# A change to a kernel

A Trainium2 kernel in Tile. Each change is traced through the code before it is run; then its result is given, and at the end why.

## The inputs

From the reference program:

~~~python
D_MODEL = 1024
BATCH = 1
SEQ = 256
DEPTH = 1
PLE_DIM = 256
EPS = 1e-6
SSD_HEADS = 16
SSD_HEAD_DIM = 64
SSD_INNER = SSD_HEADS * SSD_HEAD_DIM
SSD_GROUPS = 2
SSD_STATE = 64
SSD_CONV = 4
SSD_CHUNK = 128
SSD_CONV_CH = SSD_INNER + 2 * SSD_GROUPS * SSD_STATE
ATT_HEADS = 16
ATT_HEAD_DIM = 64
ATT_INNER = ATT_HEADS * ATT_HEAD_DIM
MOBA_BLOCK = 256
MOBA_TOPK = 3
MOBA_QCHUNK = 16
ROPE_THETA = 10000.0
IN_SPLITS = (SSD_INNER, SSD_CONV_CH, SSD_HEADS, ATT_INNER, ATT_INNER, ATT_INNER, D_MODEL, D_MODEL)
IN_WIDTH = 7440
N_GROUPS = 4
EXPERTS_PER_GROUP = 8
TOPK_IN_GROUP = 2
D_EXPERT = 256
HY_WIDTH = 512
HY_ORDER = 2
SHORT_CONV = 3
FILTER_EMB = 33
FILTER_HIDDEN = 64
DECAY_TARGET = 1e-2
FAST_DECAY = 0.3
SLOW_DECAY = 1.5
MIN_DECAY = math.log(DECAY_TARGET) / SLOW_DECAY
MAX_DECAY = math.log(DECAY_TARGET) / FAST_DECAY
MLA_HEADS = 8
QK_NOPE = 64
QK_ROPE = 32
QK_DIM = QK_NOPE + QK_ROPE
V_DIM = 64
Q_LORA = 384
KV_LORA = 256
ATTN_WIDTH = MLA_HEADS * V_DIM
def setup_inputs(seed=0):
    out = dict(first_inputs(seed))
    for name, value in second_inputs(seed + 1).items():
        if name != "x":
            out[name + "_2"] = value
    return out
def setup_inputs(seed=0):
    import zlib
    import numpy as np
    out = dict(_drawn_inputs(seed))
    spreads = {}
    factors = {'b_router_group': 8.0,
     'b_router_expert': 3.567,
     'ple_norm_w': 6.897,
     'g_norm_2': 8.0,
     'b_gate_2': 8.0,
     'b_short_2': 8.0,
     'b_f1_2': 8.0,
     'freq_1_2': 8.0,
     'b_f2_2': 8.0,
     'freq_2_2': 8.0,
     'hy_bias_2': 3.079,
     'g_cq_2': 64.0,
     'g_ckv_2': 64.0,
     'g_qn_2': 64.0,
     'g_kn_2': 64.0}
    for name, (base, spread) in spreads.items():
        noise = np.random.default_rng([zlib.crc32(name.encode()), seed]).standard_normal(out[name].shape)
        drawn = base * np.exp(spread * noise) if base else spread * noise
        out[name] = __import__('jax').numpy.asarray(drawn.astype(out[name].dtype))
    for name, factor in factors.items():
        out[name] = (out[name] * factor).astype(out[name].dtype)
    return out
~~~

## The kernel

This version passes the check below. Parts that the changes do not touch are left out, as marked.

~~~python
import math
from contextlib import ExitStack, nullcontext
import numpy as np
import concourse.bass as bass
import concourse.tile as tile
from concourse import mybir
from concourse._compat import with_exitstack
F32 = mybir.dt.float32
F32R = mybir.dt.float32r
BF16 = mybir.dt.bfloat16
I32 = mybir.dt.int32
AF = mybir.ActivationFunctionType
OP = mybir.AluOpType
AX = mybir.AxisListType
PSUM = bass.MemoryType.PSUM
P = 128
NT = 2
T = 256
D = 1024
KD = 8
# ... lines 21 to 23 left out
NQ = 8
# ... lines 25 to 34 left out
NHA = 3
YB = 9
PLO = "ao0B ao1A gh2A gh2B ho1A ho1B hy1B hy2A hy2B hy4B hy5B low0A low1A low2A pg0A pg0B pg1B uq0B uq1A wo1A wo1B wo3A za0A za0B za1A za1B"
# ... lines 38 to 43 left out
WQ = {(1, 0, 0): 10}
PHI = ""
# ... lines 46 to 51 left out
NHC = 4
# ... lines 53 to 96 left out
        self.tiles, self.n = tiles, n
# ... lines 98 to 106 left out
def tile_two_blocks(ctx: ExitStack, tc: tile.TileContext, a: dict, tap=None, upto="all"):
    nc = tc.nc
    V, S, G, PE, SP = nc.vector, nc.scalar, nc.gpsimd, nc.tensor, nc.sync
    SH = G
    tap = tap or (lambda name, ap: None)
    def pool(stack, name, bufs=1, **k):
# ... lines 113 to 115 left out
    ring = pool(ctx, "ring", NR)
    ps = pool(ctx, "ps", 1, space=PSUM)
    def mm(out, lhsT, rhs, start, stop, **k):
        return PE.matmul(out=out, lhsT=lhsT, rhs=rhs, start=start, stop=stop, **k)
    def hp(tag):
        return tc.high_priority(HPD[tag]) if tag in HPD else nullcontext()
    def follow(i):
        return tc.keep_in_program_order(i)
    def act(out, in_, func, **k):
        return S.activation(out=out, in_=in_, func=func, **k)
    def tt(out, in0, in1, op):
        return V.tensor_tensor(out=out, in0=in0, in1=in1, op=op)
# ... lines 128 to 133 left out
        return V.scalar_tensor_tensor(out=out, in0=in0, scalar=s, in1=in1, op0=op0, op1=op1)
    def gs(out, in0, s1, op0, s2, op1):
        return G.tensor_scalar(out=out, in0=in0, scalar1=s1, scalar2=s2, op0=op0, op1=op1)
    def psum(tag, shape, name):
        tag = PTG.get(name, tag)
        return ps.tile(shape, F32, tag=tag, bufs={"mm": 2, "sc": 4, "tr": 2}[tag], name=name)
    xpool = pool(ctx, "xpool")
    x_t = xpool.tile([P, NT, D], F32, tag="x", name="x_t")
# ... lines 142 to 145 left out
    ident = cst[:, 0:128]
# ... lines 147 to 160 left out
    ones = const.tile([P, P], F32, name="ones")
# ... lines 162 to 166 left out
    def to_split(src, hi, lo):
        act(hi, src, AF.Copy)
        tt(lo, src, hi.bitcast(F32), OP.subtract)
    class Split:
        def __init__(self, hl, srcs, kt, n, load=None, pool_lo=(), pool_hi=(), first=False):
            self.kp = min(kt, max(1, HW // n))
            self.parts = []
            for i, k in enumerate(range(0, kt, self.kp)):
# ... lines 175 to 180 left out
                hi = hl.tile([P, m, n], F32R, tag="wsh", name="wsh")
                lo = hl.tile([P, m, n], F32R, tag="wsl", name="wsl")
# ... lines 183 to 194 left out
        def hi(self, k, c0, c1):
            return self.parts[k // self.kp][0][:, k % self.kp, c0:c1]
        def lo(self, k, c0, c1):
# ... lines 198 to 224 left out
    def tm_tile(out, w, x, t, c0, c1, kn=KD, ks=None):
        xh, xl = x
        tsl = slice(t * P, (t + 1) * P)
        for k in ks or range(kn):
            wh, wl = w.hi(k, c0, c1), w.lo(k, c0, c1)
            for i, (l, r) in enumerate(((xh, wh), (xh, wl), (xl, wh))):
                mm(out, l[:, k, tsl], r, k + i == 0, k == kn - 1 and i == 2)
    def tm_halves(out, w, x, halves=(0, 1)):
        for n in halves:
            for t in range(NT):
                for k in range(4 * n, 4 * n + 4):
                    wh, wl = w.hi(k, 0, T), w.lo(k, 0, T)
                    for i, (l, r) in enumerate(((x[0], wh), (x[0], wl), (x[1], wh))):
                        mm(out[:, t, :], l[:, k, t * P : (t + 1) * P], r, k + t + i == 0, k == KD - 1 and t == 1 and i == 2,
                           skip_group_check=True)
    def tm_pair(out, w, x, c0, c1, late=(6, 7)):
        xh, xl = x
        order = [[k for k in range(KD) if k not in late], list(late)]
        for n, ks in enumerate(order):
# ... lines 244 to 269 left out
    def transposed_pair(src, wname, hi, lo, k, tag="tr"):
# ... lines 271 to 278 left out
    def transposed(src, wname, hi, lo, tag="tr"):
# ... lines 280 to 287 left out
        V.tensor_reduce(out=ss, in_=parts, axis=AX.X, op=OP.add)
# ... lines 289 to 299 left out
    def eload(i, after=None):
# ... lines 301 to 311 left out
    def quad_weights(q):
        while len(loaded) < 24 * q + 24:
            loaded.append(eload(len(loaded)))
        w = loaded[24 * q : 24 * q + 24]
        return w[:16], w[16:]
    with ExitStack() as pa:
        hl = pool(pa, "ahl", NHA)
# ... lines 319 to 335 left out
        ones_b = ones.bitcast(BF16)[:, 0:P]
# ... lines 337 to 341 left out
        for i in range(2):
            v0.append(ring.tile([P, 4, 260], F32, tag="w", name="w"))
# ... lines 344 to 349 left out
        for t in range(NT):
            xs = [x_t[:, t, hf * 512 : hf * 512 + 512] for hf in range(2)]
# ... lines 352 to 398 left out
        for j in range(5):
            p = proj(h, "pxbc")
            with hp(f"cv{j}"):
# ... lines 402 to 404 left out
                for c in range(2):
# ... lines 406 to 410 left out
                    th = s1("th")
# ... lines 412 to 416 left out
            if j == 0:
# ... lines 418 to 428 left out
                ang, args = s2("ang")[:, 0, :], s2("args")
# ... lines 430 to 447 left out
        follow(V.tensor_copy(id_b, ident))
        msl_b = mid.tile([P, 2, P], BF16, name="msl_b")
        V.tensor_copy(msl_b, mask_sl.rearrange("p (o l) -> p o l", o=1).broadcast_to([P, 2, P]))
# ... lines 451 to 453 left out
        with hp("dt"):
            tt(dtr.rearrange("p t (a b) -> p t a b", a=4), vdt[:, :, :, 256:260],
               rc("dt_bias").rearrange("p (o a b) -> p o a b", o=1, a=4).broadcast_to([P, NT, 4, 4]), OP.add)
# ... lines 457 to 471 left out
            stt(da, dt, -1.0, ae.rearrange("p (o h) -> p o h", o=1).broadcast_to([P, NT, 16]), OP.mult, OP.mult)
        xdt = b8("xdt", [P, NT, D])
        for t in range(NT):
            for k in range(0, KD, 4):
                p = psum("tr", [P, 4, P], "pxt")
                for j in range(4):
                    PE.transpose(p[:, j, :], xf[:, k + j, t * P : (t + 1) * P], ident)
                with hp("xd"):
                    tt(xdt[:, t, k * P : (k + 4) * P].rearrange("p (h d) -> p h d", d=64),
                       p.rearrange("p j (e d) -> p (j e) d", d=64),
                       dt[:, t, 2 * k : 2 * k + 8].rearrange("p (h o) -> p h o", o=1).broadcast_to([P, 8, 64]),
                       OP.mult)
        cb = mid.tile([P, 2, 3, P], F32, name="cb")
        for g in range(2):
            p = psum("tr", [P, 3, P], "pcb")
# ... lines 487 to 490 left out
            act(cb[:, g, :, :], p, AF.Copy)
# ... lines 492 to 497 left out
        def z_chunk(j):
            p = proj(h, "pz")
            with hp(f"z{j}"):
                th = s2("thz")
                act(th, p, AF.Tanh, scale=0.5)
                stt(zs[:, 2 * j : 2 * j + 2, :], th, 1.0, p, OP.add, OP.mult)
        def ssd_group(j):
            g = j // 2
            L = mid.tile([P, 4, 3, P], F32, tag="t6", name="L", bufs=2)
            for hq in range(2):
                r = psum("sc", [P, 2, NT, P], "pr")
                mm(r[:, :, 0, :], id_b, msl_b, True, False, skip_group_check=True)
                for e in range(2):
                    hd = 4 * j + 2 * hq + e
                    mm(r[:, e], hsel[0:48, hd : hd + 1].broadcast_to([48, P]), arow[0:48], False, False,
                       skip_group_check=True)
# ... lines 514 to 518 left out
                mm(r[:, :, 1, :], id_b, msl_b, False, True, skip_group_check=True)
# ... lines 520 to 522 left out
            for hq in range(2):
                i = 2 * j + hq
                with hp(f"lc{j}"):
                    Lf = L[:, 2 * hq : 2 * hq + 2].rearrange("p h b l -> p h (b l)")
                    tt(Lf, Lf, cb[:, g, :, :].rearrange("p (o b) l -> p o (b l)", o=1).broadcast_to([P, 2, 3 * P]), OP.mult)
                py = psum("tr", [P, T], "py")
                for e in range(2):
                    e4 = 2 * hq + e
                    hd = 4 * j + e4
                    o = py[64 * e : 64 * e + 64, :]
                    mm(o, xdt[:, 0, hd * 64 : hd * 64 + 64], L[:, e4, 0:2, :], True, False)
                    mm(o[:, P:], xdt[:, 1, hd * 64 : hd * 64 + 64], L[:, e4, 2, :], False, True)
                with hp(f"ye{j}"):
                    yt = s1("yt")
                    stt(yt, xf[:, i, :], vc("d_skip", i), py, OP.mult, OP.add)
                    stt(zs[:, i, :], yt, 0.5, zs[:, i, :], OP.mult, OP.mult)
        y = lt("yh", "yh"), lt("yl", "yl")
        def ssd_norm(g):
            sl = slice(4 * g, 4 * g + 4)
            with hp(f"sq{g}"):
                sq = mid.tile([P, 4, T], F32, tag="t6", name="sq", bufs=2)
                act(sq, zs[:, sl, :], AF.Square)
                sqs = s1("sqs")
                V.tensor_reduce(out=sqs, in_=sq.rearrange("p i l -> p l i"), axis=AX.X, op=OP.add)
            p = psum("tr", [P, 2], "pss")
            for t in range(NT):
                mm(p[:, t : t + 1], sqs[:, t * P : (t + 1) * P], ones[:, 0:1], True, True)
            with hp(f"rr{g}"):
# ... lines 551 to 554 left out
                for t in range(NT):
                    ts(dg[:, t, :], ident, rr[:, t : t + 1], OP.mult)
            rs = psum("tr", [P, T], "prs")
            mm(rs, ones, dg.rearrange("p t l -> p (t l)"), True, True)
            with hp(f"yn{g}"):
                for i in range(4 * g, 4 * g + 4):
                    stt(zs[:, i, :], zs[:, i, :], vc("ssd_norm_w", i), rs, OP.mult, OP.mult)
                    to_split(zs[:, i, :], y[0][:, i, :], y[1][:, i, :])
        at = lt("ath", "ath"), lt("atl", "atl")
        def attn_group(i, q, k, steps):
            pss = [psum("sc", [P, 3, P], f"psc{e}") for e in range(4)]
            for t in range(NT):
                for e in range(4):
                    r = slice(64 * (e // 2), 64 * (e // 2) + 64)
# ... lines 569 to 593 left out
            for hq in range(2):
                po = psum("tr", [P, T], "po")
                pts = []
                for e in range(2):
                    ptp = psum("sc", [P, 3, P], "ptp")
                    for b in range(3):
                        PE.transpose(ptp[:, b, :], pt[:, 2 * hq + e, b, :], ident)
                    pT = rope_p.tile([P, 3, P], F32, tag="pT", name="pT", bufs=2)
                    with hp(f"pT{i}"):
                        if e == 0:
                            act(pT, ptp, AF.Copy)
                        else:
                            V.tensor_copy(pT, ptp)
                    pts.append(pT)
                for e in range(2):
                    hs = slice(64 * (2 * hq + e), 64 * (2 * hq + e) + 64)
# ... lines 610 to 613 left out
                with hp(f"as{i}"):
                    to_split(po, at[0][:, r, :], at[1][:, r, :])
        def rope(p, tag):
            A, Bm = s2("rA"), s2("rB")
            tt(A, p, cos_t.rearrange("p (o l) -> p o l", o=1).broadcast_to([P, 2, T]), OP.mult)
            tt(Bm, p, sin_t.rearrange("p (o l) -> p o l", o=1).broadcast_to([P, 2, T]), OP.mult)
            r = rope_p.tile([P, 2, T], F32, tag="uq", name=tag + "r", bufs=2)
            tt(r, A[:, 0:1, :].broadcast_to([P, 2, T]), Bm[:, 1:2, :].broadcast_to([P, 2, T]), OP.subtract)
# ... lines 622 to 625 left out
        def prefetch(n, after=None):
            for _ in range(min(n, NE9 + 3 * NE2 + NK + NE3 - len(loaded))):
                loaded.append(eload(len(loaded), after))
# ... lines 629 to 634 left out
        def gate_then(p):
            tg = late.tile([P, 2, T], F32, tag="tg", name="tg", bufs=2)
            act(tg, p, AF.Tanh, scale=0.5)
            gates.append(tg)
        advance(proj_steps(h, "pq", q_then), 99)
        pac = psum("tr", [P, 2, 32], "pac")
        follow(mm(pac[:, 0, :], tri, da.rearrange("p t h -> p (t h)"), True, True))
        mm(pac[:, 1, 0:16], ones, da[:, 0, :], True, True)
# ... lines 643 to 646 left out
        pat = psum("tr", [P, NT, P], "pat")
# ... lines 648 to 650 left out
        act(arow[0:48], pat[0:48], AF.Copy)
        tt(arow[32:48], pat[32:48], arow[32:48].bitcast(F32), OP.subtract)
        hsel = small.tile([P, 16], F32R, name="hsel")
        follow(V.tensor_copy(hsel[0:32], ident[0:32, 0:16]))
        follow(V.tensor_copy(hsel[32:48], ident[32:48, 32:48]))
# ... lines 656 to 658 left out
        for i in range(4):
# ... lines 660 to 663 left out
            for o in ORD[i]:
# ... lines 665 to 668 left out
                else:
                    attn_group(i, q, k, proj_steps(h, "pq", q_then) if i < 3 else proj_steps(h, "pg", gate_then))
# ... lines 671 to 679 left out
        def gate():
            if not gates:
                gate_then(proj(h, "pg"))
            return gates.pop()
# ... lines 684 to 692 left out
        for j in range(4):
            sl = slice(2 * j, 2 * j + 2)
# ... lines 695 to 699 left out
            with hp(f"so{j}"):
                stt(tg, tg, 1.0, p, OP.add, OP.mult)
                tt(m1[:, sl, :], m1[:, sl, :], tg, OP.add)
                to_split(m1[:, sl, :], m[0][:, sl, :], m[1][:, sl, :])
# ... lines 704 to 707 left out
        def x1_chunk(j):
            sl = slice(j * T, (j + 1) * T)
            p = psum("tr", [P, 2, T], "pxm")
            for i in range(2):
                for t in range(NT):
                    k = 2 * j + i
                    PE.transpose(p[:, i, t * P : (t + 1) * P], x_t[:, t, k * P : (k + 1) * P], ident)
            act(xj[:, 0, :], x_t[:, 0, sl], AF.Square, accum_out=ssx[:, 0, j : j + 1])
            V.tensor_tensor_reduce(xj[:, 1, :], x_t[:, 1, sl], x_t[:, 1, sl], 1.0, 0.0, OP.mult, OP.add,
                                   ssx[:, 1, j : j + 1])
            hw = late.tile([P, 2, T], F32, tag="tg", bufs=2, name="hw")
            for i in range(2):
                k = 2 * j + i
                ts(hw[:, i, :], p[:, i, :], vc("moe_norm_w", k), OP.mult)
                for t in range(NT):
                    mm(plg[:, t, :], hw[:, i, t * P : (t + 1) * P], wr[:, k, :], k == 0 and t == 0, k == KD - 1,
                       skip_group_check=True)
        for j in range(4):
# ... lines 726 to 729 left out
                tm_halves(p, w, m, (n,))
                if n == 0 and j > 0:
                    with hp(f"xc{j}"):
                        x1_chunk(j - 1)
            sl = slice(j * T, (j + 1) * T)
            with hp(f"xo{j}"):
                for t in range(NT):
                    stt(x_t[:, t, sl], p[:, t, :], 0.5, x_t[:, t, sl], OP.mult, OP.add)
        x1_chunk(3)
        tap("x1", x_t)
    if upto == "A":
        return
    with ExitStack() as pm:
        erp["er1"] = er1 = pool(pm, "er1", NE1)
        mo = pool(pm, "mo")
# ... lines 745 to 767 stand in the diff
        for t in R:
            stt(lg[:, t, :], plg[:, t, :], rstd[:, t : t + 1], rc("b_router"), OP.mult, OP.add)
        for t in R:
            V.tensor_reduce(out=gm[:, t], in_=lg[:, t, 0:4], axis=AX.X, op=OP.max)
        for t in R:
            stt(gq[:, t], lg[:, t, 0:4], gm[:, t], desc4, OP.is_equal, OP.mult)
        for t in R:
            V.tensor_reduce(out=gqm[:, t], in_=gq[:, t], axis=AX.X, op=OP.max)
        for t in R:
            ts(goh[:, t, :, 0], gq[:, t], gqm[:, t], OP.is_equal)
        for t in R:
            tt(pr[:, t], lg[:, t, 4:36].rearrange("p (g e) -> p g e", g=4), bc(goh[:, t], 8), OP.mult)
        for t in R:
            V.tensor_reduce(out=es[:, t], in_=pr[:, t].rearrange("p g e -> p e g"), axis=AX.X, op=OP.add)
        es_o = [es[:, t].rearrange("p (o e) -> p o e", o=1).broadcast_to([P, 8, 8]) for t in R]
        es_i = [bc(es[:, t].rearrange("p (e o) -> p e o", o=1), 8) for t in R]
        for t in R:
            tt(eq[:, t], es_o[t], es_i[t], OP.is_equal)
        for t in R:
            tt(beat[:, t, :, 0:8], es_o[t], es_i[t], OP.is_gt)
        for t in R:
            tt(beat[:, t, :, 8:16], eq[:, t], low8, OP.mult)
# ... lines 790 to 793 left out
        for t in R:
            tt(asg[:, t], bc(goh[:, t], 8), a8[:, t].broadcast_to([P, 4, 8]), OP.mult)
        keep_warm(W1)
        prk = psum("tr", [P, 3, 32], "prk")
        mm(prk[:, 0, :], stri_b, asgf[:, 0, :], True, True)
        mm(prk[:, 1, :], stri_b, asgf[:, 1, :], True, False)
        mm(prk[:, 1, :], ones_b, asgf[:, 0, :], False, True)
        mm(prk[:, 2, :], ones_b, asgf[:, 0, :], True, False)
        mm(prk[:, 2, :], ones_b, asgf[:, 1, :], False, True)
        pos = st("pos", 32)
        stt(pos, prk[:, 0:2, :], 1.0, asgf, OP.add, OP.mult)
        ohs = {}
        def make_oh(q):
            es_ = slice(4 * q, 4 * q + 4)
            oh = mo.tile([P, NT, 4, CAP], F32, tag="oh", bufs=2, name="oh")
            for t in range(NT):
                tt(oh[:, t], bc(pos[:, t, es_].rearrange("p (e o) -> p e o", o=1), CAP),
                   iota1.rearrange("p (o s) -> p o s", o=1).broadcast_to([P, 4, CAP]), OP.is_equal)
            ohs[q] = oh.rearrange("p t e s -> p t (e s)")
        cnt = mo.tile([P, 1], F32, name="cnt")
        cnti = mo.tile([P, 1], I32, name="cnti")
        comb = st("comb", NQ, 5)
        comb4 = comb[:, :, :, 0:4]
        def combine_weights():
            gd, gw, ex, w1, w2 = st("gd", 4), st("gw", 1), st("ex", 1), st("w1", 1), st("w2", 1)
            tt(gd, lg[:, :, 0:4], bc(gm, 4), OP.subtract)
            act(gd, gd, AF.Exp)
            V.tensor_reduce(out=gw, in_=gd, axis=AX.X, op=OP.add)
            V.reciprocal(gw, gw)
            oh12, tv, vv = st("oh12", 2, 8), st("tv", 2, 8), st("vv", 2, 1)
            for i in range(2):
                ts(oh12[:, :, i, :], rk, float(i), OP.is_equal)
                tt(tv[:, :, i, :], oh12[:, :, i, :], es, OP.mult)
            V.tensor_reduce(out=vv, in_=tv, axis=AX.X, op=OP.add)
            tt(ex, vv[:, :, 1, :], vv[:, :, 0, :], OP.subtract)
            act(ex, ex, AF.Exp)
            ts(w1, ex, 1.0, OP.add)
            V.reciprocal(w1, w1)
            tt(w1, w1, gw, OP.mult)
            tt(w2, w1, ex, OP.mult)
            ew = st("ew", 1, 8)
            tt(oh12[:, :, 0, :], oh12[:, :, 0, :], bc(w1, 8), OP.mult)
            tt(oh12[:, :, 1, :], oh12[:, :, 1, :], bc(w2, 8), OP.mult)
            tt(ew[:, :, 0, :], oh12[:, :, 0, :], oh12[:, :, 1, :], OP.add)
            for t in R:
                tt(comb4[:, t].rearrange("p (g e) b -> p g e b", g=4), bc(goh[:, t], 8).rearrange("p g (e b) -> p g e b", b=4),
                   ew[:, t].broadcast_to([P, 4, 8]).rearrange("p g (e b) -> p g e b", b=4), OP.mult)
                V.tensor_copy(comb[:, t, :, 4:5], rstd[:, t : t + 1].rearrange("p (q o) -> p q o", q=1).broadcast_to([P, NQ, 1]))
            V.tensor_reduce(out=cnt, in_=prk[:, 2, :], axis=AX.X, op=OP.max)
            V.tensor_copy(cnti, cnt)
        acc = [psum("sc", [P, 512], f"acc{i}") for i in range(4)]
        xe = mo.tile([P, KD, P], F32, name="xe")
        filler = None
        def fill():
# ... lines 848 to 929 stand in the diff
        er3s.close()
        erp["er1b"] = pool(pm, "er1b", NE3)
        quad(2)
        er2s.close()
        er9s.close()
        ftabs = pool(ctx, "ftabs", side="right")
        sK = ftabs.tile([P, 2, 2, 512], F32, name="sK")
        sL = ftabs.tile([P, 2, 2, 512], F32, name="sL")
        ftab = ftabs.tile([P, 4, P], F32R, name="fth"), ftabs.tile([P, 4, P], F32R, name="ftl")
        with ExitStack() as pf:
            ft = pool(pf, "ft")
            fw = ft.tile([P, 2433], F32, name="fw")
            SP.dma_start(fw[0:65, :], a["w_filt"])
            delta = ft.tile([1, 512], F32, name="delta")
            SP.dma_start(delta, a["delta"])
            raw_f = ft.tile([P, 4, P], F32, name="raw_f")
            SP.dma_start(raw_f, a["dft_f"])
            dec = ft.tile([P, 3, 512], F32, name="dec")
# ... lines 948 to 954 stand in the diff
                sin_reduced(hx[0:64, :], r, t_, k_)
                return hx
            def filters():
                h1 = layer(w1f, zT, 0)
                to_split(raw_f, *ftab)
                yield
                h2 = layer(w2f, h1[0:64, :], 1)
                V.memset(h2[64:65, :], 0.0)
# ... lines 963 to 969 stand in the diff
                for o in range(2):
                    parts = []
                    for side in (((0, 0, 0), (1, P, 2)), ((0, P + 1, 1), (1, 0, 0))):
                        ks = []
# ... lines 974 to 980 stand in the diff
                        for op in (OP.add, OP.subtract):
                            kc = ft.tile([P, 512], F32, tag="kc", bufs=2, name="kc")
                            tt(kc, ks[0], ks[1], op)
                            parts.append([ft.tile([P, 512], F32R, tag="k" + n, bufs=4, name="k" + n) for n in "hl"])
                            to_split(kc, *parts[-1])
                        yield
                    for i in range(2):
                        pg_ = []
# ... lines 989 to 995 stand in the diff
                        tt(sK[:, o, i, :], sK[:, o, i, :], pg_[1], OP.add)
                        yield
            quad(3)
            filler = filters()
            quad(4)
            quad(5)
            quad(6)
            for _ in filler:
                pass
            filler = None
        tap("sK", sK)
        tap("sL", sL)
        ctabs = ExitStack()
        ctab = pool(ctabs, "ctab", side="right")
        ple = ctab.tile([P, NT, D], F32, name="ple")
        fnw = ctab.tile([P, D], F32, name="fnw")
        with ExitStack() as pp:
            pt_ = pool(pp, "pp")
            phl = pool(pp, "phl", 2)
            pT = pt_.tile([P, 2, T], F32, name="pT_")
            G.dma_start(pT, a["p"])
            def load_ple(i):
                raw = pt_.tile([P, 1, D], F32, name=f"raw_ple{i}")
                G.dma_start(raw, a["w_ple"][:, i : i + 1, :])
                return raw
            pp_ = pt_.tile([P, 2, T], F32R, name="pph"), pt_.tile([P, 2, T], F32R, name="ppl")
            wraw = [load_ple(i) for i in range(2)]
            def ple_product():
                to_split(pT, *pp_)
                wp = Split(phl, None, 2, D, lambda i: wraw[i])
                yield
# ... lines 1027 to 1033 stand in the diff
            with tc.If(nover > CAP), ExitStack() as po_:
# ... lines 1035 to 1041 stand in the diff
                        ts(xo[:, t, :], x_t[:, t, ks], rstd[:, t : t + 1], OP.mult)
                        PE.transpose(p[:, t * P : (t + 1) * P], xo[:, t, :], ident)
                    ts(ho[k // 4][:, k % 4, :], p, vc("moe_norm_w", k), OP.mult)
                co = st("co", 32)
                ts(co, pos, float(CAP), OP.is_gt)
                for t in range(NT):
                    co4 = co[:, t].rearrange("p (q e) -> p q e", e=4)
                    stt(co4, co4, 0.5, comb4[:, t], OP.mult, OP.mult)
                with tc.For_i(0, 32) as e:
                    ow = []
                    for i in range(6):
                        w = ov.tile([P, 1024], F32, tag="w", bufs=6, name="wo")
                        SP.dma_start(w, a["w_e"][bass.ds(e, 1), i].rearrange("o p n -> p (o n)"))
                        ow.append(w)
                    for t in range(NT):
# ... lines 1057 to 1063 stand in the diff
                        V.tensor_copy(cc, co[:, t, bass.ds(e, 1)])
                        stt(th, th, cc, p[:, T:], OP.mult, OP.mult)
                        pht = psum("tr", [P, 2, P], "phto")
                        for f in range(2):
                            PE.transpose(pht[:, f, :], th[:, f * P : (f + 1) * P], ident)
                        hT = mo.tile([P, 2, P], F32, tag="hT", name="hTo")
                        act(hT, pht, AF.Copy)
                        for c in range(2):
                            p = psum("mm", [P, 512], "pyo")
                            for f in range(2):
                                mm(p, hT[:, f, :], ow[4 + f][:, c * 512 : (c + 1) * 512], f == 0, f == 1)
                            sl = slice(c * 512, (c + 1) * 512)
                            tt(x_t[:, t, sl], x_t[:, t, sl], p, OP.add)
            filler = ple_product()
            quad(7)
            for _ in filler:
                pass
            filler = None
        tap("ple", ple)
        tap("x2", x_t)
    if upto == "M":
        return
    with ExitStack() as pc:
        hl = pool(pc, "chl", NHC)
# ... lines 1088 to 1092 left out
        def c8(slots, name, dt=F32, shape=None, n=4):
            return Stack([c4(i, name + str(i), dt, shape) for i in slots], n)
# ... lines 1095 to 1098 left out
        def wc(name, j, kt=KD, n=T):
            lo, hi = ([i for i in range(2) if f"{name}{j}{'AB'[i]}" in s.split()] for s in (PLO, PHI))
            with hp(f"c{name}{j}"):
                return Split(hl, lambda i: a["w_c"][C_OFF[name, j] + i], kt, n, pool_lo=lo, pool_hi=hi)
# ... lines 1103 to 1115 left out
        follow(ts(hb16, vec[:, o0 : o0 + 16], 0.5, OP.mult))
        g = c8((0, 1), "gh_", F32R), c8((2, 3), "gl_", F32R)
        with hp("gT"):
            transposed(x_t, "ple_norm_w", *g)
        w = wc("pg", 0)
        follow(SP.dma_start(fnw, a["row"][:, ROW_COLS["final_norm_w"][0] :].partition_broadcast(P)))
        ss = small.tile([P, NT], F32, tag="ss", name="ss_p")
        junk = c4(12, "junk", shape=[P, D])
        with hp("sqp"):
            for t in range(NT):
                act(junk, x_t[:, t, :], AF.Square, accum_out=ss[:, t : t + 1])
# ... lines 1127 to 1131 left out
        for j in range(4):
            if j:
                w = wc("pg", j)
            p = psum("mm", [P, 2, T], "ppg")
            if "pg" in CMJ:
                for t in range(NT):
                    tm_tile(p[:, t, :], w, g, t, 0, T)
            else:
                tm_halves(p, w, g)
            if j:
                transposed_pair(x_t, "g_norm_2", *hu, 2 * j - 2)
            sl = slice(j * T, (j + 1) * T)
            with hp(f"pe{j}"):
                jk = y2k("jk")
                for t in range(NT):
                    th = s1("thp")
                    act(th, p[:, t, :], AF.Tanh, scale=r2h[:, t : t + 1])
                    stt(th, th, 1.0, ple[:, t, sl], OP.add, OP.mult)
                    stt(x_t[:, t, sl], th, 0.5, x_t[:, t, sl], OP.mult, OP.add)
                    act(jk[:, t, :], x_t[:, t, sl], AF.Square, accum_out=ssx[:, t, j : j + 1])
                    (V if j == 3 else G).tensor_tensor(out=x_t[:, t, sl], in0=x_t[:, t, sl], in1=fnw[:, sl], op=OP.mult)
                    act(jk[:, t, :], x_t[:, t, sl], AF.Square, accum_out=ssw[:, t, j : j + 1])
        transposed_pair(x_t, "g_norm_2", *hu, 6)
# ... lines 1155 to 1166 left out
        def low_chunk(c0, n):
            w = wc("low", c0 // 256, KD, n)
            p = psum("mm", [P, 2, T], "pcq")
            tm_pair(p, w, hu, 0, n)
            with hp(f"lo{c0 // 256}"):
                for t in range(NT):
                    act(cqs[:, t, c0 : c0 + n], p[:, t, :n], AF.Copy, scale=r34[:, t : t + 1])
        low_chunk(0, 256)
        xn = c8((10, 11), "xn2", shape=[P, D], n=1)
        ts(xn[:, 0, :], x_t[:, 0, :], r34[:, 0:1], OP.mult)
        act(xn[:, 1, :], x_t[:, 1, :], AF.Copy, scale=r34[:, 1:2])
        h = kept("h2")
        if LOQ == 0:
            low_chunk(256, 256)
        with hp("h2"):
# ... lines 1182 to 1185 left out
        x4 = x_t
        for t in range(NT):
            G.tensor_scalar(out=x4[:, t, :], in0=x_t[:, t, :], scalar1=r3[:, t : t + 1], scalar2=1.0, op0=OP.mult,
# ... lines 1189 to 1199 left out
        for k in range(5):
            p = psum("tr", [P, T], "pct")
            for t in range(NT):
                PE.transpose(p[:, t * P : (t + 1) * P], cqn[:, t, k * P : (k + 1) * P], ident)
            (dh, dl), w, i = (cq, vc("g_cq_2", k), k) if k < 3 else (ckv, vc("g_ckv_2", k - 3), k - 3)
            act(dh[:, i, :], p, AF.Copy, scale=w)
# ... lines 1206 to 1211 left out
        to_split(raw, *gtab)
# ... lines 1213 to 1215 left out
        def up_proj():
            for j in range(2):
                w = wc("uq", j, 3, 384)
                for t in range(NT):
                    p = psum("mm", [P, 384], "puq")
                    tm_tile(p, w, cq, t, 0, 384, 3)
                    with hp("qs"):
                        act(q_s[:, t, 4 * j : 4 * j + 4, :].rearrange("p h d -> p (h d)"), p, AF.Copy)
            w = wc("ukv", 0, 2, 1024)
            for t in range(NT):
                for c in range(2):
                    p = psum("mm", [P, 4, P], "pukv")
                    tm_tile(p.rearrange("p h d -> p (h d)"), w, ckv, t, c * 512, c * 512 + 512, 2)
                    with hp("ks"):
                        act(k_s[:, t, 4 * c : 4 * c + 4, 0:64], p[:, :, 0:64], AF.Copy)
                        if (t, c) in VSA:
                            act(v_s[:, t, 4 * c : 4 * c + 4, :], p[:, :, 64:128], AF.Copy)
                        else:
                            V.tensor_copy(v_s[:, t, 4 * c : 4 * c + 4, :], p[:, :, 64:128])
            for t in range(NT):
                V.tensor_copy(k_s[:, t, :, 64:96],
                              cqs[:, t, 640:672].rearrange("p (o d) -> p o d", o=1).broadcast_to([P, 8, 32]))
        def qk_head(src, gname, tag):
# ... lines 1239 to 1241 left out
            for t in range(NT):
                for i, (c0, gg) in enumerate(((0, g1), (16, g2), (16, g1), (0, g2))):
                    G.tensor_tensor(out=tab[:, t, i, :], in0=rcos[:, t, c0 : c0 + 16], in1=gg, op=OP.mult)
            with hp(tag):
# ... lines 1246 to 1253 left out
                for t in range(NT):
                    if gi:
                        (G if t in KNG else V).tensor_tensor(out=src[:, t], in0=src[:, t], in1=rh[:, t].broadcast_to([P, 8, 96]), op=OP.mult)
                    t1, t2 = src[:, t, :, 64:80], src[:, t, :, 80:96]
                    tmp = y2k("rt", shape=[P, 4, 8, 16])
                    for i, tx in enumerate((t1, t2, t1, t2)):
                        G.tensor_tensor(out=tmp[:, i], in0=tx, op=OP.mult,
                                        in1=tab[:, t, i, :].rearrange("p (o d) -> p o d", o=1).broadcast_to([P, 8, 16]))
# ... lines 1262 to 1264 left out
            for hd in range(0, 8, 2):
                p = psum("tr", [P, 2, T], "pqk")
                for e in range(2):
                    for t in range(NT):
                        PE.transpose(p[0:96, e, t * P : (t + 1) * P], src[:, t, hd + e, :], ident)
                gv = vc("g_nope", gi)[0:96]
                act(dst[0:96, hd : hd + 2, :], p[0:96], AF.Copy, scale=gv)
            return dst, rh
        us = [c4((10, 11, 13)[i], "u%d" % i) for i in range(3)]
        def hy_chunk(j):
            p = proj(h, "hy", j)
            with hp(f"hy{j}"):
# ... lines 1277 to 1279 left out
                act(u[:, :, 1 : T + 1], p, AF.Copy)
# ... lines 1281 to 1291 left out
        def token_major(src, put):
            for t in range(NT):
                p = psum("tr", [P, 512], "put")
                for i in range(4):
                    PE.transpose(p[:, i * P : (i + 1) * P], parity(src[:, i, :])[:, t, :], ident)
                put(t, p)
        def spectrum(o, zc):
            up = [None] * 4
            for c in (0, 2, 1, 3):
                up[c] = p = psum("sc", [P, 512], "pU")
                for n, (l, r) in enumerate(((0, 0), (0, 1), (1, 0))):
                    mm(p, ftab[l][:, c, :], zc[r][:, c // 2, :], n == 0, n == 2)
            Y = c8((2, 8), "Yh", F32R, [P, 2, 512], 2), c8((3, 9), "Yl", F32R, [P, 2, 512], 2)
            def tmp(name):
                return y2k(name, shape=[P, 512])
            with hp(f"sp{o}"):
                u, v = [], []
                for i in range(2):
                    od = tmp("od")
                    act(od, up[2 + i], AF.Copy)
                    for lst, op in ((u, OP.add), (v, OP.subtract)):
                        lst.append(tmp("uv"))
                        tt(lst[-1], up[i], od, op)
                for i, op in ((0, OP.subtract), (1, OP.add)):
                    yw = []
                    for side, x, k in ((0, u, sK), (1, v, sL)):
# ... lines 1318 to 1322 left out
                        yw.append(f)
                    sd = tmp("sd")
                    tt(sd, yw[0], yw[1], OP.add)
                    to_split(sd, Y[0][:, i, :], Y[1][:, i, :])
                    tt(yw[0], yw[0], yw[1], OP.subtract)
                    to_split(yw[0], Y[0][:, 2 + i, :], Y[1][:, 2 + i, :])
            return Y
        def silu2(dst, name, j):
            p = proj(h, name, j)
            with hp(f"si{name}{j}"):
                th = y2k("thz")
                act(th, p, AF.Tanh, scale=0.5)
                stt(dst[:, 2 * j : 2 * j + 2, :], th, 1.0, p, OP.add, OP.mult)
# ... lines 1336 to 1345 left out
        def inverse(Y, t, name):
            p = psum("tr", [P, 512], name)
            n = 0
            for c in (2 * t, 2 * t + 1):
                for l, y_ in ((0, 0), (0, 1), (1, 0)):
                    mm(p, gtab[l][:, c, :], Y[y_][:, c, :], n == 0, n == 5)
                    n += 1
            return p
        def first_spectrum():
            v = c4(0, "vth", F32R, [P, NT, 512]), c4(1, "vtl", F32R, [P, NT, 512])
            with hp("v1"):
                token_major(us[0], lambda t, p: to_split(p, v[0][:, t, :], v[1][:, t, :]))
            tap("u0", us[0])
            st_["Y"] = spectrum(0, v)
        def first_gate():
            st_["x1"] = x1t = c4(10, "x1t", shape=[P, NT, 512])
            with hp("x1"):
                token_major(us[1], lambda t, p: act(x1t[:, t, :], p, AF.Copy))
# ... lines 1364 to 1464 left out
        for br in range(2):
            for j in range(2):
# ... lines 1467 to 1473 left out
                for cc in range(2):
# ... lines 1475 to 1478 left out
                    sl = slice(4 * j + 2 * cc, 4 * j + 2 * cc + 2)
# ... lines 1480 to 1487 left out
        for j in range(4):
            w = wc("wo", j)
            p = psum("mm", [P, 2, T], "pwo2")
            sl = slice(j * T, (j + 1) * T)
# ... lines 1492 to 1500 left out
def _parts(w, kt, n, width=1024):
# ... lines 1502 to 1504 left out
    for j in range(c.shape[0]):
        parts = []
# ... lines 1507 to 1515 left out
def _prep(inp):
# ... lines 1517 to 1539 left out
    wg, wu, wd = (g["w_exp_" + n][0].reshape(NQ, 4, -1, w) for n, w in (("gate", 256), ("up", 256), ("down", 1024)))
# ... lines 1541 to 1573 left out
    th = np.pi * (((2 * np.arange(P)[:, None, None] + 1) * (2 * np.arange(P)[None, None, :] + np.arange(NT)[None, :, None])) % 1024) / 512.0
# ... lines 1575 to 1628 left out
def kernel(**inputs):
# ... lines 1630 to 1632 left out
    arrays, args = {}, {}
    for name, m in _prep(inputs).items():
        arrays[f"in_{name}"] = m
        args[name] = nc.dram_tensor(f"in_{name}", m.shape, mybir.dt.from_np(m.dtype), kind="ExternalInput").ap()
    args["out"] = nc.dram_tensor("out_0", (P, NT, D), F32, kind="ExternalOutput").ap()
# ... lines 1638 to 1641 left out
~~~

## The check

Each version is built for the chip and then run in the instruction-level simulator with its race detector on. The run must end, and the outputs must be finite and agree with the reference within bounds. A version can fail by a data race, a semaphore race, a deadlock, NaN or inf, wrong values, a read of memory that it has not written, or a refusal by the build. The simulator fills memory that was never written with NaN and refuses most reads of bytes that still belong to an earlier tile. Tile gives a tile its slot at its first write; tiles of one tag take their slots in the order in which the code first writes them, while other ready work may be reordered; a deadlock over slots is found when the kernel is built. The race detector takes semaphore waits and drains, with what follows from them, as order. Queue order serves between TensorE's matmuls and transposes, except in the row-tile case below; on another engine it does not order a compute instruction's write after an earlier compute instruction's read, whatever the distance. It also counts as data races, when nothing orders them, two engines on one PSUM bank and 32-partition quadrant, reads included; two matmuls from different row tiles of one tiling mode into one bank and quadrant; and two Pool instructions in which different Q7 cores both read or both write the same 16 partitions, the cores being counted from each operand's start partition. A wait on an engine's compute instruction covers its earlier compute instructions. Most reads of SBUF or PSUM bytes last written under another tensor's name are refused, padding included.

## Change 1, to the kernel above

~~~diff
--- before.py
+++ after.py
@@ -745,23 +745,30 @@
         erp["er0"] = pool(pm, "er0", NE0)
         rstd = rstd_of("m", row_ss("m", ssx, mo), D, mo)
         quad_weights(0)
-        ones_b = mo.tile([P, P], BF16, name="ones_b")
+        bits = mo.tile([P, 2, P], BF16, tag="Yl", name="bits")
+        ones_b, stri_b = bits[:, 0, :], bits[:, 1, :]
         V.memset(ones_b, 1.0)
-        stri_b = mo.tile([P, P], BF16, name="stri_b")
         V.tensor_copy(stri_b, stri)
+        warm_b = ones.bitcast(BF16)[:, 0:P]
+        def pmm(*args, **k):
+            return follow(mm(*args, **k))
+        def ptranspose(out, in_):
+            return follow(PE.transpose(out, in_, ident))
         def keep_warm(n):
             if n:
                 p = psum("tr", [P, 2, P], "pwarm")
                 for _ in range(n):
-                    mm(p, ones_b, ones_b.rearrange("p (o n) -> p o n", o=1).broadcast_to([P, 2, P]), True, True)
+                    pmm(p, warm_b, warm_b.rearrange("p (o n) -> p o n", o=1).broadcast_to([P, 2, P]), True, True)
         def st(name, *sh, dt=F32):
             return mo.tile([P, NT, *sh], dt, name=name)
         def bc(ap, n):
             return ap.broadcast_to([*ap.shape[:-1], n])
-        lg, gm, goh, gq, gqm = st("lg", 36), st("gm", 1), st("goh", 4, 1), st("gq", 4), st("gqm", 1)
-        pr, es = st("pr", 4, 8), st("es", 8)
+        lg = mo.tile([P, NT, 36], F32, tag="Q", name="lg")
+        gm, goh, gq, gqm = st("gm", 1), st("goh", 4, 1), st("gq", 4), st("gqm", 1)
+        pr = mo.tile([P, NT, 4, 8], F32, tag="hT", name="pr")
+        es = st("es", 8)
         beat = mo.tile([P, NT, 8, 16], F32, tag="hT", name="beat")
-        eq = mo.tile([P, NT, 8, 8], F32, tag="th", name="eq")
+        eq = mo.tile([P, NT, 8, 8], F32, tag="Yh", name="eq")
         rk, a8, asg = st("rk", 8), st("a8", 1, 8), st("asg", 4, 8, dt=BF16)
         asgf = asg.rearrange("p t g e -> p t (g e)")
         R = range(NT)
@@ -848,82 +855,114 @@
             if filler is not None:
                 next(filler, None)
         def gather(q):
-            make_oh(q)
             for k in range(0, KD, 2):
                 p = psum("tr", [P, 2, P], "pxe")
                 for i in range(2):
                     for t in range(NT):
-                        mm(p[:, i, :], x_t[:, t, (k + i) * P : (k + i + 1) * P], ohs[q][:, t, :], t == 0, t == 1)
+                        pmm(p[:, i, :], x_t[:, t, (k + i) * P : (k + i + 1) * P], ohs[q][:, t, :], t == 0, t == 1)
                 act(xe[:, k, :], p[:, 0, :], AF.Copy, scale=vc("moe_norm_w", k))
                 ts(xe[:, k + 1, :], p[:, 1, :], vc("moe_norm_w", k + 1), OP.mult)
-        def quad(q):
-            if q == 0:
-                gather(0)
-                combine_weights()
-            ohf = ohs[q]
-            wg, wd = quad_weights(q)
-            if q + 1 < NQ:
-                quad_weights(q + 1)
-            pg = psum("mm", [P, 512], "pgu")
-            for k in range(KD):
-                for j in range(4):
-                    mm(pg[32 * j : 32 * j + 32, :], xe[:, k, 32 * j : 32 * j + 32],
-                       wg[4 * (k // 2) + j][:, k % 2, :], k == 0, k == KD - 1)
-                if k % 2:
-                    fill()
-            pqt = psum("tr", [P, T], "pqt")
-            for t in range(NT):
-                PE.transpose(pqt[:, t * P : (t + 1) * P], ohf[:, t, :], ident)
-            last = q == NQ - 1
-            Q = mo.tile([P, T], F32 if last else F32R, tag="Q", name="Q")
-            V.tensor_copy(Q, pqt)
+        scales, waiting, slots = {}, [], {}
+        def slot_weights(q):
             pcs = psum("tr", [P, 5], "pcs")
             for t in range(NT):
-                mm(pcs, ohf[:, t, :], comb[:, t, q, :], t == 0, t == 1)
+                pmm(pcs, ohs[q][:, t, :], comb[:, t, q, :], t == 0, t == 1)
             cj = mo.tile([P, 4], F32, tag="cj", bufs=2, name="cj")
             cs = mo.tile([P, 1], F32, tag="cs", bufs=2, name="cs")
             hr = mo.tile([P, 1], F32, tag="hr", bufs=2, name="hr")
             ts(hr, pcs[:, 4:5], 0.5, OP.mult)
             V.tensor_tensor_reduce(cj, pcs[:, 0:4], blk4, 2.0, 0.0, OP.mult, OP.add, cs)
             stt(cs, cs, hr, hr, OP.mult, OP.mult)
-            th = mo.tile([P, T], F32, tag="th", name="thm")
+            scales[q] = hr, cs
+        def slot_rows(q):
+            pqt = psum("tr", [P, T], "pqt")
+            for t in range(NT):
+                ptranspose(pqt[:, t * P : (t + 1) * P], ohs[q][:, t, :])
+            slots[q] = Q = mo.tile([P, T], F32 if q == NQ - 1 else F32R, tag="Q", name="Q")
+            V.tensor_copy(Q, pqt)
+        def gate_up(q, ks, pg, wg):
+            for k in ks:
+                for j in range(4):
+                    pmm(pg[32 * j : 32 * j + 32, :], xe[:, k, 32 * j : 32 * j + 32],
+                        wg[4 * (k // 2) + j][:, k % 2, :], k == 0, k == KD - 1)
+        def scatter(q, c, p):
+            Y = [mo.tile([P, 512], F32R, tag=n, name="Y" + n[-1]) for n in ("Yh", "Yl")]
+            to_split(p, *Y)
+            def add():
+                for i, y in enumerate(Y):
+                    for t in range(NT):
+                        pmm(acc[2 * t + c], slots[q][:, t * P : (t + 1) * P], y, q == 0 and i == 0, False,
+                            skip_group_check=True)
+            return add
+        def down(q, wd, hT, py, fs, cs):
+            for f in fs:
+                for c in cs:
+                    for j in range(4):
+                        if q == NQ - 1 and (f, c, j) in WQ:
+                            keep_warm(WQ[f, c, j])
+                        pmm(py[c][32 * j : 32 * j + 32, :], hT[:, f, 32 * j : 32 * j + 32],
+                            wd[4 * f + j][:, 0, c * 512 : (c + 1) * 512], f == 0, f == 1)
+        def last_scatter(q, py):
+            for c in range(2):
+                for n in range(2):
+                    sl = slice(n * T, (n + 1) * T)
+                    y = mo.tile([P, T], F32, tag=("Yh", "Yl")[n], name="Y")
+                    act(y, py[c][:, sl], AF.Copy)
+                    for t in range(NT):
+                        pmm(acc[2 * t + c][:, sl], slots[q][:, t * P : (t + 1) * P], y, False, n == 1,
+                            skip_group_check=True)
+                        xs = x_t[:, t, c * 512 + n * T : c * 512 + n * T + T]
+                        tt(xs, xs, acc[2 * t + c][:, sl], OP.add)
+        def quad(q):
+            last = q == NQ - 1
+            if q == 0:
+                make_oh(0)
+                gather(0)
+                combine_weights()
+            wg, wd = quad_weights(q)
+            if not last:
+                quad_weights(q + 1)
+                make_oh(q + 1)
+            pg = psum("mm", [P, 512], "pgu")
+            gate_up(q, (0, 1), pg, wg)
+            while waiting:
+                waiting.pop()()
+            if q == 0:
+                slot_weights(0)
+            slot_rows(q)
+            fill()
+            for k in range(2, KD, 2):
+                gate_up(q, (k, k + 1), pg, wg)
+                fill()
+            hr, cs = scales.pop(q)
+            th = mo.tile([P, T], F32, tag="Yh", name="thm")
             act(th, pg[:, 0:T], AF.Tanh, scale=hr)
             stt(th, th, 1.0, pg[:, 0:T], OP.add, OP.mult)
             stt(th, th, cs, pg[:, T:], OP.mult, OP.mult)
-            if q + 1 < NQ:
+            if last:
+                fill()
+            else:
                 gather(q + 1)
-            else:
-                fill()
             pht = psum("tr", [P, 2, P], "pht")
             for f in range(2):
-                PE.transpose(pht[:, f, :], th[:, f * P : (f + 1) * P], ident)
+                ptranspose(pht[:, f, :], th[:, f * P : (f + 1) * P])
             hT = mo.tile([P, 2, P], F32, tag="hT", name="hT")
             act(hT, pht, AF.Copy)
+            if not last:
+                slot_weights(q + 1)
             py = [psum("mm", [P, 512], f"pyd{c}") for c in range(2)]
-            for f in range(2):
-                for c in range(2):
-                    for j in range(4):
-                        if q == NQ - 1 and (f, c, j) in WQ:
-                            keep_warm(WQ[f, c, j])
-                        mm(py[c][32 * j : 32 * j + 32, :], hT[:, f, 32 * j : 32 * j + 32],
-                           wd[4 * f + j][:, 0, c * 512 : (c + 1) * 512], f == 0, f == 1)
-            fill()
-            for c in range(2):
-                for n in range(2):
-                    sl = slice(n * T, (n + 1) * T)
-                    if last:
-                        Y = [mo.tile([P, T], F32, tag="Y" + "hl"[n], name="Y")]
-                        act(Y[0], py[c][:, sl], AF.Copy)
-                    else:
-                        Y = [mo.tile([P, T], F32R, tag="Y" + i, name="Y" + i) for i in "hl"]
-                        to_split(py[c][:, sl], *Y)
-                    for t in range(NT):
-                        for i, y in enumerate(Y):
-                            mm(acc[2 * t + c][:, sl], Q[:, t * P : (t + 1) * P], y, q == 0 and n == 0 and i == 0,
-                               last and n == 1, skip_group_check=True)
-                        if last:
-                            xs = x_t[:, t, c * 512 + n * T : c * 512 + n * T + T]
-                            tt(xs, xs, acc[2 * t + c][:, sl], OP.add)
+            if last:
+                down(q, wd, hT, py, (0, 1), (0, 1))
+                fill()
+                last_scatter(q, py)
+                return
+            down(q, wd, hT, py, (0, 1), (0,))
+            add = scatter(q, 0, py[0])
+            down(q, wd, hT, py, (0, 1), (1,))
+            add()
+            waiting.append(scatter(q, 1, py[1]))
+            if q == NQ - 2:
+                waiting.pop()()
         keep_warm(W2)
         quad(0)
         quad(1)
@@ -948,7 +987,7 @@
             w1f, w2f, w3f, zT = fw[0:33, 0:64], fw[0:64, 64:128], fw[0:65, 128:2176], fw[0:33, 2176:2433]
             def layer(w, x, i):
                 p = psum("tr", [P, T + 1], "pfl")
-                mm(p[0:64, :], w, x, True, True)
+                pmm(p[0:64, :], w, x, True, True)
                 r, k_, t_ = (ft.tile([64, T + 1], F32, tag=n, name=n) for n in ("fr", "fk", "ftm"))
                 ts(r, p[0:64, :], vc("filt", 2 * i)[0:64], OP.add, vc("filt", 2 * i + 1)[0:64], OP.mult)
                 hx = ft.tile([P, T + 1], F32, tag="fh", bufs=2, name="fh")
@@ -963,7 +1002,7 @@
                 V.memset(h2[64:65, 0:1], 1.0)
                 yield
                 p = psum("tr", [P, 512], "pdc")
-                mm(p, ones[0:1, :], delta, True, True)
+                pmm(p, ones[0:1, :], delta, True, True)
                 for i in range(3):
                     act(dec[:, i, :], p, AF.Exp, scale=vc("decay", i))
                 yield
@@ -974,7 +1013,7 @@
                         for d, c0, i in side:
                             p = psum("tr", [P, 512], "pkf")
                             c = (2 * o + d) * 512
-                            mm(p, h2[0:65, c0 : c0 + P], w3f[:, c : c + 512], True, True)
+                            pmm(p, h2[0:65, c0 : c0 + P], w3f[:, c : c + 512], True, True)
                             kf = ft.tile([P, 512], F32, tag="kf", bufs=4, name="kf")
                             tt(kf, p, dec[:, i, :], OP.mult)
                             ks.append(kf)
@@ -989,7 +1028,7 @@
                         for c in (i, 2 + i):
                             p = psum("tr", [P, 512], "psp")
                             for n, (l, r) in enumerate(((0, 0), (0, 1), (1, 0))):
-                                mm(p, ftab[l][:, c, :], parts[c][r], n == 0, n == 2)
+                                pmm(p, ftab[l][:, c, :], parts[c][r], n == 0, n == 2)
                             pg_.append(p)
                         act(sK[:, o, i, :], pg_[0], AF.Copy)
                         tt(sL[:, o, i, :], sK[:, o, i, :], pg_[1], OP.subtract)
@@ -1027,7 +1066,11 @@
                 for t in range(NT):
                     for c in range(2):
                         p = psum("tr", [P, 512], "pple")
-                        tm_tile(p, wp, pp_, t, c * 512, c * 512 + 512, 2)
+                        n = 0
+                        for k in range(2):
+                            for l, r in ((0, wp.hi), (0, wp.lo), (1, wp.hi)):
+                                pmm(p, pp_[l][:, k, t * P : (t + 1) * P], r(k, c * 512, c * 512 + 512), n == 0, n == 5)
+                                n += 1
                         act(ple[:, t, c * 512 : c * 512 + 512], p, AF.Copy)
                         yield
             nover = nc.values_load(cnti[0:1, 0:1], min_val=0, max_val=512)
@@ -1035,7 +1078,7 @@
                 ov = pool(po_, "ov")
                 ho = tuple(ov.tile([P, KD // 2, T], F32, tag="ho", bufs=2, name="ho") for _ in range(2))
                 for k in range(KD):
-                    xo = mo.tile([P, NT, P], F32, tag="th", name="xo")
+                    xo = mo.tile([P, NT, P], F32, tag="hT", name="xo")
                     ks = slice(k * P, (k + 1) * P)
                     p = psum("tr", [P, T], "pxo")
                     for t in range(NT):
@@ -1057,7 +1100,7 @@
                         p = psum("mm", [P, 512], "pgo")
                         for k in range(KD):
                             mm(p, ho[k // 4][:, k % 4, t * P : (t + 1) * P], ow[k // 2][:, 512 * (k % 2) : 512 * (k % 2) + 512], k == 0, k == KD - 1)
-                        th = mo.tile([P, T], F32, tag="th", name="tho")
+                        th = mo.tile([P, T], F32, tag="Yh", name="tho")
                         act(th, p[:, 0:T], AF.Tanh, scale=0.5)
                         stt(th, th, 1.0, p[:, 0:T], OP.add, OP.mult)
                         cc = mo.tile([P, 1], F32, tag="cs", bufs=2, name="cc")
~~~

### Trace

1. Hunks in order.
- 745: `ones_b`, `stri_b` become halves of `bits` (tag "Yl"); `keep_warm` reads `warm_b` from `ones`; `pmm`/`ptranspose` add `follow`; `lg` to tag "Q", `pr` to "hT", `eq` to "Yh".
- 848: `quad` is split into helpers; `th` to "Yh"; Y tiles become [P, 512] F32R; the c=1 scatter is deferred through `waiting`; `make_oh(q+1)` and `slot_weights(q+1)` move earlier.
- 948, 963, 974, 989, 1027: filler matmuls use `pmm`; the ple product is written out.
- 1035, 1057: inside the If, `xo` to "hT", `tho` to "Yh".

2. One-slot tags before the quads. `mo = pool(pm, "mo")` has `bufs=1`.
- "Yl": `bits` is last read by the `prk` matmuls; the first Yl write is in `scatter(0, 0)`. `keep_warm` no longer reads `bits`, so `keep_warm(10)` in quad 7 does not hold the slot. `warm_b` is the same view as `ones_b = ones.bitcast(BF16)[:, 0:P]` in phase A; `pwarm` has no reader.
- "Q": `lg` is last read by `tt(gd, lg[:, :, 0:4], ...)` in `combine_weights()`, which quad 0 calls before `slot_rows(0)`.
- "hT": `pr` is written, reduced into `es`, and only then is `beat` written. All `pr` reads precede the first `beat` write.
- "Yh": `eq` is last read in the printed lines by `tt(beat[..., 8:16], eq, low8)`. Lines 790 to 793 are left out.

3. Tag Yh/Yl order in quad q = 1..5, written order: Y(q-1, c1), then th(q), Y(q, c0), Y(q, c1).
- th(q) needs Y(q-1, c1) released. `waiting.pop()()` issues its add right after `gate_up(q, (0, 1))`, before the Tanh. No cycle.
- Y(q, c0) needs th(q) released: th is read by the `pht` transposes, which precede `down`.
- Y(q, c1) needs `add()` of c0, which is traced before `scatter(q, 1, ...)`. `add()` needs Y(q, c0), which needs `py[0]`, complete earlier on TensorE.
Every release lies earlier in program order than the write that waits for it.

4. Does the deferred add read the right Q? In quad q+1 the order is `waiting.pop()()` and then `slot_rows(q+1)`; the closure reads `slots[q]`. Q(q+1) is first written by `V.tensor_copy(Q, pqt)` after add(q, c1) has read Q(q). For q = 6, `if q == NQ - 2: waiting.pop()()` empties the list, so quad 7 has nothing deferred and no deferred add crosses the If block.

5. Tag "mm", 2 slots. Write order: pg(q), py0(q), py1(q), pg(q+1). With slots A/B: pg0 A, py0 B, py1 A (pg0 is freed by the last `stt` on th), pg1 needs one slot: py0 is freed by `to_split` in `scatter(0, 0)`. py0(1) needs py1(0) freed, done by `to_split` of Y(0, c1), which waits only on add(0, c0). py1(1) needs pg1 freed. Quad 7 writes pyd0 and pyd1 interleaved; py1(6) and pg(7) are both released before `down`. The `pg` group stays open across other matmuls, but these go to "sc" and "tr" banks.

6. Tag "tr", 2 slots. `prk` is held until `V.tensor_reduce(out=cnt, ...)` in `combine_weights`; gather(0) cycles the other slot, each `pxe` freed by its `act` and `ts`, neither of which needs `combine_weights`. `pcs` is freed by `ts(hr...)` and the `tensor_tensor_reduce` in the same helper. `pht` is freed by `act(hT...)`. Do fillers hold a tile across a `yield`? `pdc`, `pkf`, `psp` (two live, read by `act`, `tt`, `tt`) and `pple` are all read before their `yield`. With `follow` fixing TensorE order, each waited release belongs to earlier code.

7. Tags "oh", "hr", "cs", 2 slots each. `make_oh(q+1)` at the top of quad q needs oh(q-1) released. Its readers are gather(q-1), `slot_weights(q-1)` and `slot_rows(q-1)`, the latest in quad q-1. hr/cs(q+1) are written late in quad q while hr/cs(q) have been read by the Tanh and `stt`. `scales.pop(q)` finds q=0 from `slot_weights(0)` and q=1..7 from the previous quad.

8. Across the If. cs(7) is written in quad 6 and read in quad 7, so it stays live while the loop body takes `cc` under tag "cs". Does the loop starve? `cc` has the second slot, free since cs(6) was read; each `cc` is released by `stt(th, th, cc, ...)` before the next is written. "Yh" is free on entry by step 4. "hT" serves `xo` (k = 0..7, each read by transposes), then `hTo` in the loop; hT(6) was released by `down`. In the loop `tho` ("Yh") and `hTo` ("hT") have separate tags. oh(7) and `xe` are live across the If in the earlier version too, and the body takes neither. `x_t` updates inside the If come after gather(7).

9. Accumulation into `acc`. The Trainium skill, "PSUM — Partial Sum Buffer", states that a start clears the bits of the whole bank on the written quadrants. `acc[2t+c]` each fill a bank; `q == 0 and i == 0` starts each exactly once, over all 512 columns: c=0 in quad 0, c=1 in the deferred add in quad 1, whose closure still has q=0. Quad 7 adds fp32 halves with `False, n == 1`, as before. N = 512 fits one bank. Both operands are F32R for q<7 and F32 for q=7. Reads of `acc` by `tt` beside later matmuls into the bank are ordered by Tile's same-bank tracking.

10. `down` with `cs=(0,)` then `(1,)`: per c the groups start at f=0 in quadrants j=0..3 and stop at f=1; indices `wd[4*f+j]` are unchanged. The ple product runs (xh,wh), (xh,wl), (xl,wh) for k=0,1, six matmuls, matching `tm_tile` with `n == 0`, `n == 5`.

11. Weight rings. `quad_weights(q+1)` stays at the same place. The closings of `er3s`, `er2s`, `er9s` concern weights; deferred adds read only Q and Y in `mo`. `eload` is left out.

12. Filler counts. Quads 3 to 6 now call `fill()` 4 times rather than 5; the drain `for _ in filler` comes with add(6, c1) already issued.

13. Space. Yh and Yl grow from 1024 to 2048 bytes: +2048. Removed: "th" 1024, `ones_b` and `stri_b` 512, `lg` 288, `pr` 256: -2080. Net -32 bytes per partition.

14. Weighing. No fault is shown by the printed lines. The riskiest new accesses are the deferred add reading Q(q) and Y(q, c1) from one-slot tags, closed by `waiting.pop()()` standing before `slot_rows(q)` and the Tanh, and by the `q == NQ - 2` pop before the If. The residual risk is a slot deadlock from the forced TensorE order, which steps 3 to 8 did not find. The forecast is a pass.

Verdict before the run: it passes the check (chance of passing: 77 in 100).

### Result

The version deadlocked.

~~~text
DeadlockException: Deadlock detected!
Tile cc_5456 (needed by I-5354, BassTileConditionalBlock from kernel.py::1077) is waiting for a slot of tag 'cs' of pool 'mo' (bufs=2); only 1 of that tag's slots is held (by cs_5281), but this control-flow block can't start until as many are free as its body uses.
Tile we_5149 (needed by I-5150, InstDMACopy from kernel.py::307) is waiting for a slot of tag 'w' of pool 'er1b' (bufs=6); all of that tag's slots are held by we_5105, we_5107, we_5141, we_5143, we_5145, we_5147.
Tile w_5705 (needed by I-5706, InstDMACopy from kernel.py::178) is waiting for a slot of tag 'w' (without tag= or offset=, a tile's tag is its name) of pool 'ring' (bufs=4); all of that tag's slots are held by we_5109, we_5111, we_5113, we_5115.
If the tiles on a line above must be live at the same time, raise bufs= for their tag or give some of them another tag.
  line 1681, in kernel: with tile.TileContext(nc) as tc:
~~~

## Trying a fix

The first line names the fault. The If block needs `cc_5456` under tag 'cs' and may start only when as many slots are free as its body uses; the body takes one `cc` for each of two `t`, so both slots. `cs_5281` holds one: the change calls `slot_weights(q + 1)` in quad 6, and `hr, cs = scales.pop(q)` is read in quad 7, after the block. Before, quad 7 wrote its own `cs` there. Step 8 counted one free slot as enough. The er1b line and the ring line, held by `we_5105` to `we_5147`, likely follow, since quad 7 frees those weights. `cc` needs a tag with nothing live across the block. `cj` has two slots and no later reader; a third 'cs' slot would cost space.

~~~diff
--- before.py
+++ after.py
@@ -1104,5 +1104,5 @@
                         act(th, p[:, 0:T], AF.Tanh, scale=0.5)
                         stt(th, th, 1.0, p[:, 0:T], OP.add, OP.mult)
-                        cc = mo.tile([P, 1], F32, tag="cs", bufs=2, name="cc")
+                        cc = mo.tile([P, 1], F32, tag="cj", bufs=2, name="cc")
                         V.tensor_copy(cc, co[:, t, bass.ds(e, 1)])
                         stt(th, th, cc, p[:, T:], OP.mult, OP.mult)
~~~

The last `cj` is released after `tensor_tensor_reduce` in quad 6, so both its slots are free at the If, and quad 7 writes none. `cc` is 4 bytes in a slot made for the 16-byte `cj`, so space does not grow. The body's other tags from `mo`, "hT" and "Yh", are free by then. `cs_5281` stays live undisturbed. The remaining risk is a second slot cycle or a race in the reordered quads that the deadlock hid; a pass is likely. Chance of passing: 82 in 100.

The patched version passed the check.

The run confirms that the slots of 'cs' were the whole deadlock and that it hid no second fault that the check reports; the patched version was not run on a chip. The patch cures the fault for the check and gives up nothing of the change. It adds no tile, only a shared tag. The forecast's "The body's other tags from `mo`, "hT" and "Yh"" leaves out `co = st("co", 32)`, which has a tag of its own.

## Why change 1 failed

The deciding rule comes from the message: where, as with 'cs' here, the tiles of a tag that the body uses are all first written in it, a control-flow block starts only when as many slots of that tag are free as its whole body uses. The release of the slot that quad 6 had taken came after the block, so each waited for the other.

The `cc` line also stands in the original kernel. There `cs` was written and read within one quad, so both slots were free at the If.

On a chip. The build stops while the instructions are being ordered, so no program exists and nothing reaches a chip.

The trace in hindsight. Step 8 asked the right question, "Does the loop starve?", and closed it wrongly: "`cc` has the second slot, free since cs(6) was read; each `cc` is released by `stt(th, th, cc, ...)` before the next is written." It assumed without checking that a conditional block takes slots one tile at a time, as straight-line code does.

The printed code gave the count, and step 8 had itself found one slot held across the If. In the printed lines "cs" was also the only tag of `mo` both live across the block and used inside it, a state that the change created. Step 14's "No fault is shown by the printed lines" was therefore false, and it left this place out of its riskiest accesses. It also tied the residual risk to the forced TensorE order, while the slots that the block needs at entry decided the run. The patched version keeps the early `slot_weights(q + 1)` and that order, and passes.

The counts of 4 against 5 fills in step 12 and the net -32 bytes in step 13 recount correctly.

To carry over. When a change extends a tile's life across a control-flow block such as `tc.If`, list the tags that the body allocates and compare the slots that the whole body uses with the slots free at entry. One free slot did not serve here, where the body traced two tiles of a two-slot tag.
